# A change to a kernel

A Trainium2 kernel in Tile. Each change is traced through the code before it is run; then its result is given, and at the end why.

## The inputs

From the reference program:

~~~python
D_MODEL = 2048
BATCH = 1
SEQ = 256
DEPTH = 1
CHUNK = 64
N_MEM = 256
N_BRANCH = 3
D_CONV = D_MODEL // 2
CONV_WIDTH = 31
ATTN_HEAD_DIM = 64
D_ATTN = D_MODEL // 2
N_ATTN_HEADS = D_ATTN // ATTN_HEAD_DIM
LEFT_CHUNKS = 8
BAND = LEFT_CHUNKS + 1
MAX_REL = 256
N_MEM_HEADS = 4
D_MEM = D_MODEL // 2
MEM_HEAD_DIM = D_MEM // N_MEM_HEADS
D_FF = ((8 * D_MODEL // 3 + 255) // 256) * 256
FFN_CONV_WIDTH = 3
D_IN = 2 * D_CONV + 3 * D_ATTN + D_MEM + N_BRANCH * D_MODEL
SPLITS = (2 * D_CONV, 2 * D_CONV + 3 * D_ATTN, 2 * D_CONV + 3 * D_ATTN + D_MEM)
EPS = 1e-6
NEG_INF = -1e30
HEAD_DIM = 64
N_MIXERS = 4
HEADS_PER_MIXER = 8
GROUP_WIDTH = HEADS_PER_MIXER * HEAD_DIM
MIX_WIDTH = N_MIXERS * GROUP_WIDTH
N_HEADS_TOTAL = N_MIXERS * HEADS_PER_MIXER
SCALE = HEAD_DIM ** -0.5
REL_BUCKETS = 32
REL_MAX_DIST = 2048
DILATED_CONFIGS = ((128, 1), (512, 4), (2048, 16))
SWA_WINDOW = 128
SWA_KV_HEADS = 2
MOBA_BLOCK = 256
MOBA_TOPK = 3
NSA_KV_HEADS = 2
NSA_CMP_BLOCK = 32
def setup_inputs(seed=0):
    out = dict(first_inputs(seed))
    for name, value in second_inputs(seed + 1).items():
        if name != "x":
            out[name + "_2"] = value
    return out
def setup_inputs(seed=0):
    import zlib
    import numpy as np
    out = dict(_drawn_inputs(seed))
    spreads = {}
    factors = {'mem_norm_g': 7.987,
     'gate_b': 2.787,
     'conv_b': 2.804,
     'conv_ln_b': 5.496,
     'rel_bias': 4.691,
     'ffn_conv_b': 2.709,
     'norm1_g_2': 8.0,
     'norm2_g_2': 3.362,
     'nsa_pe_k_2': 8.0,
     'nsa_cmp_w1_k_2': 2.932,
     'nsa_cmp_w2_k_2': 2.779,
     'sinks_2': 64.0,
     'mix_norm_g_2': 8.0,
     'final_g_2': 7.968}
    for name, (base, spread) in spreads.items():
        noise = np.random.default_rng([zlib.crc32(name.encode()), seed]).standard_normal(out[name].shape)
        drawn = base * np.exp(spread * noise) if base else spread * noise
        out[name] = __import__('jax').numpy.asarray(drawn.astype(out[name].dtype))
    for name, factor in factors.items():
        out[name] = (out[name] * factor).astype(out[name].dtype)
    return out
~~~

## The kernel

This version passes the check below. Parts that the changes do not touch are left out, as marked.

~~~python
from collections import deque
from contextlib import ExitStack
import numpy as np
import concourse.bass as bass
import concourse.tile as tile
from concourse import mybir
from concourse.masks import make_identity
F32 = mybir.dt.float32
F32R = mybir.dt.float32r
AF = mybir.ActivationFunctionType
OP = mybir.AluOpType
AX = mybir.AxisListType
T = 256
D = 2048
NKT = D // 128
EPS = 1e-6
NEG = -1e30
# ... lines 18 to 26 left out
        self.before, self.after = before, after
        self.kk = max(1, 2048 // self.C)
        self.banks = None
class Kernel:
# ... lines 31 to 45 left out
        self.psum = ctx.enter_context(tc.tile_pool(name="psum", bufs=1, space=P))
        self.free_banks, self.bank_of = deque(range(8)), {}
        self.dram = ctx.enter_context(tc.tile_pool(name="dram", bufs=1, space=bass.MemoryType.DRAM))
        self.tmp = ctx.enter_context(tc.tile_pool(name="tmp", bufs=2))
# ... lines 50 to 62 left out
    def bank(self):
        b = self.free_banks.popleft()
        t = self.psum.tile([128, 512], F32, name=self.name("ps"), tag=f"ps{b}")
        self.bank_of[id(t)] = (b, t)
        return t
    def done(self, *ts):
        for t in ts:
            self.free_banks.append(self.bank_of.pop(id(t))[0])
# ... lines 71 to 89 left out
    def _load(self):
        src, n = self.loads[self.loaded]
        wt = self.U(ring=True)
# ... lines 93 to 98 left out
    def _split(self, c):
        n, off, width = c[:3]
        t, size = self.loads[n]
        wt = t[:, off:off + width]
# ... lines 103 to 117 left out
    def _mm(self, g, j, wh, wl):
        nc = self.nc
        first, last = j == 0, j == len(g.kts) - 1
# ... lines 121 to 126 left out
        for b in range(nb):
            ps = g.banks[b]
            if g.tm:
# ... lines 130 to 133 left out
                ts = slice(tt * 128, tt * 128 + 128)
# ... lines 135 to 173 left out
    def bg(self, q, fn):
        self.queues.setdefault(q, deque()).append(fn)
# ... lines 176 to 186 left out
    def flush(self, q, until=None):
        d = self.queues.get(q)
        while d and (until is None or until not in self.reached):
            d.popleft()()
# ... lines 191 to 196 left out
    def free(self, *ts):
        for t in ts:
            u, _, ring = self.unit_of.pop(id(t))
            (self.ring if ring else self.free_units).append(u)
            self.resize(0)
# ... lines 202 to 239 left out
        ps = self.bank()
# ... lines 241 to 249 left out
        st = {}
# ... lines 251 to 262 left out
    def small(self, shape, tag, bufs=2, dt=F32):
        return self.tmp.tile(shape, dt, name=self.name(tag), tag=tag, bufs=bufs)
    def rstd(self, ss, n, width):
        nc = self.nc
        r = self.small([128, 16], "rstd", 3)
        nc.scalar.activation(r[:, :width], ss, AF.Sqrt, bias=self.eps, scale=1.0 / n)
        nc.vector.reciprocal(r[:, :width], r[:, :width])
        return r
    def table(self, f):
        self.nc.scalar.activation(self.small([128, 1], "se", 4), self.eps, f)
    def to_fm(self, xs, kt, units, scale):
        nc = self.nc
        ps = self.bank()
# ... lines 276 to 289 left out
        for tt in range(2):
# ... lines 291 to 303 left out
    def load_norm(self, src, g, key):
        nc = self.nc
        st = {}
# ... lines 307 to 310 left out
        def norm(tt):
            x = st["x"][tt]
            sq = self.U()
            ss = self.small([128, 1], "ss", 4)
# ... lines 315 to 328 left out
    def copy(self, out, src, scale=None):
        self.turn = not getattr(self, "turn", False)
        if self.turn:
            if scale is None:
                self.nc.scalar.copy(out, src)
            else:
                self.nc.scalar.activation(out, src, AF.Identity, scale=scale)
        elif scale is None:
            self.nc.vector.tensor_copy(out, src)
        else:
            self.nc.vector.tensor_scalar(out, src, scale, None, op0=OP.mult)
    def out_to_fm(self, o, h, l, kt, scale=None, rev=True):
        nc = self.nc
        ps = self.bank()
# ... lines 343 to 360 left out
    def block1(self):
# ... lines 362 to 383 left out
        def square(n):
            sq = self.small([128, 512], "ev")
            c = n % 4 * 512
            nc.scalar.activation(sq, mem[n // 4][:, c:c + 512], AF.Square, accum_out=self.ss[:, n:n + 1])
        def mem_rstd():
            ss = self.small([128, 2], "ss2")
# ... lines 390 to 393 left out
        self.ss = self.ctile([128, 8], "ss0")
# ... lines 395 to 404 left out
        self.add(Gemm(wkv, mn, mk, cols=(0, 1024)))
# ... lines 406 to 437 left out
        def keep(key, scale=None, rev=False):
# ... lines 439 to 446 left out
        self.add(Gemm(wkv, mn2, mv, cols=(1024, 2048), tm=True, after=lambda: self.free_hl(self.mn)))
# ... lines 448 to 464 left out
        self.add(Gemm(w_in, xn, gt, cols=(1024, 2048)))
        self.add(Gemm(w_in, xn, a, cols=(0, 1024), after=after_a))
# ... lines 467 to 491 left out
                    self.bg("ev", lambda: nc.gpsimd.tensor_add(m, m, t))
# ... lines 493 to 497 left out
                        self.bg("ev", lambda: nc.vector.scalar_tensor_tensor(
                            l[:, s], m, 0.5, h[:, s].bitcast(F32), op0=OP.mult, op1=OP.subtract))
# ... lines 500 to 505 left out
        for order, (br, key, w, q) in enumerate(((1, "att", "w_attn_out", "attn"), (2, "mem", "w_mem_out", "attn"),
                                                 (0, "conv", "w_conv_out", "conv"))):
# ... lines 508 to 535 left out
        def after_o():
            self.free_hl(mhl)
            fm(1)
            ss = self.small([128, 2], "ss2")
            nc.vector.tensor_reduce(ss, self.ss.rearrange("p (t k) -> p t k", t=2), axis=AX.X, op=OP.add)
            r = self.rstd(ss, D, 2)
            def spread():
                rest = self.spread_tokens(r)
                def end():
# ... lines 545 to 554 left out
    def pipeline(self, q, items, lag, pad=0):
        end = max(n + (len(it) - 1) * lag for n, it in enumerate(items)) + 1
        for a in range(end):
            def go(a=a):
                for s in range(9, -1, -1):
                    n = a - s * lag
                    if 0 <= n < len(items) and s < len(items[n]):
                        items[n][s]()
            self.bg(q, go)
            for _ in range(pad):
                self.bg(q, lambda: None)
# ... lines 566 to 572 left out
    def head_stages(self, qf, kf, v, bias, G, n, sink=None, fin=None, last=False):
        nc = self.nc
        st = {}
        def scores():
# ... lines 577 to 586 left out
            for t, (s, bs) in enumerate(((slice(0, 128), slice(128, 256)), (slice(128, 384), slice(0, 256)))):
                nc.vector.tensor_tensor_reduce(p[:, s], sc[:, s], B[:, bs], op0=OP.add, op1=OP.max,
                                               scale=1.0, scalar=NEG, accum_out=mx[:, t:t + 1])
# ... lines 590 to 630 left out
        def done(G, grp):
            if grp == 0:
                self.H["att"] = [[self.U(F32R), self.U(F32R)]]
            h, l = self.H["att"][0]
            self.out_to_fm(G["o"], h, l, grp * 2)
# ... lines 636 to 713 left out
        st = {}
# ... lines 715 to 784 left out
    def ffn(self):
# ... lines 786 to 792 left out
        NB = (DFF + 1023) // 1024
# ... lines 794 to 808 left out
        def val(blk, nb):
            def evac(b, ps):
# ... lines 811 to 815 left out
                def go():
# ... lines 817 to 819 left out
                    if b == nb - 1:
                        self.free(u)
                self.bg("ev", go)
            return evac
        def gate(blk, nb):
            stages = [[] for _ in range(nb)]
            def evac(b, ps):
                if b == 0:
                    S["u"] = self.U()
                s = slice(b * 512, b * 512 + 512)
                u, L = S["u"], {}
                self.times(u[:, s], ps, self.Rh)
                def s0():
                    g = L["g"] = self.small([128, 512], "prob", 3)
                    conv(g, u[:, s], 44 + blk * 8 + b * 2)
                    if b == nb - 1:
                        self.free(u)
                def s1():
                    L["t"] = self.small([128, 512], "pts", 3)
                    nc.scalar.activation(L["t"], L["g"], AF.Tanh, scale=0.5)
                    nc.gpsimd.tensor_mul(L["g"], L["g"], S["val"][:, s])
                    if b == nb - 1:
                        self.free(S["val"])
                def s2():
# ... lines 844 to 846 left out
                    nc.scalar.activation(hid[blk][0][:, s], L["g"], AF.Copy, scale=0.5)
# ... lines 848 to 851 left out
                stages[b] = [s0, s1, s2, s3]
                if b == nb - 1:
                    self.pipeline("ev", stages, 1, 1)
                    self.bg("ev", lambda: self.reached.add(("hid", blk)))
            return evac
        def down(blk, cb):
            last = blk == NB - 1
            def evac(b, ps):
# ... lines 860 to 863 left out
                if last:
                    self.final1(tt, c)
            return evac
        def add_down(blk):
            kts = range(blk * 8, min(44, blk * 8 + 8))
            for cb in range(2):
                fin = None
                if cb == 1:
                    fin = lambda: (self.free(*hid[blk]), self.after_ffn() if blk == NB - 1 else None)
                def xh(j):
                    if j == 0:
                        self.flush("ev", ("hid", blk))
                    return self.xget([hid[blk]])(j)
                self.add(Gemm(wd, xh, down(blk, cb), kts=kts,
                              cols=(cb * 1024, cb * 1024 + 1024), tm=True, after=fin))
# ... lines 879 to 886 left out
    def prepare2(self):
# ... lines 888 to 890 left out
        self.mod = self.dram.tile([6, D], F32, name="mod", tag="mod")
        def vectors():
# ... lines 893 to 895 left out
            t = self.small([128, 16], "rstd", 3)
            nc.scalar.activation(t, self.col["c"], AF.Tanh, scale=0.5)
            nc.vector.scalar_tensor_tensor(self.col["c"], t, 1.0, self.col["c"], op0=OP.add, op1=OP.mult)
            nc.vector.tensor_scalar(self.col["c"], self.col["c"], 0.5, None, op0=OP.mult)
        def tables():
# ... lines 901 to 905 left out
            def rest():
                ps = self.bank()
# ... lines 908 to 917 left out
        def start(g):
            A[g] = self.U()
            nc.gpsimd.memset(A[g], 0.0)
            nc.gpsimd.dma_start(A[g][0:1, :], i["ada_b_2"][:, order[g] * D:order[g] * D + D])
        def use(g, kt, wt):
            if g == 0 and kt == 0:
                self.flush("norm", "c")
                start(0)
            a = A[g]
            nc.vector.scalar_tensor_tensor(a, wt, self.col["c"][:, kt:kt + 1], a, op0=OP.mult, op1=OP.add)
# ... lines 928 to 932 left out
        def total(g):
            a = A.pop(g)
            for k in range(4):
                ps = self.bank()
                s = slice(k * 512, k * 512 + 512)
                nc.tensor.matmul(ps[0:1, :], self.ones[:, 0:1], a[:, s], start=True, stop=True)
                nc.scalar.copy(a[0:1, s], ps[0:1, :])
                self.done(ps)
            nc.gpsimd.dma_start(self.mod[order[g]:order[g] + 1, :], a[0:1, :])
            self.free(a)
# ... lines 943 to 946 left out
        def second():
# ... lines 948 to 956 left out
            u = self.small([128, 16], "rstd", 3)
            nc.vector.tensor_reduce(u, t.rearrange("p (k e) -> p e k", e=16), axis=AX.X, op=OP.add)
            def rest():
                ps = self.bank()
                nc.tensor.matmul(ps[:, 0:16], self.ones, u, start=True, stop=True)
                nc.tensor.transpose(ps[0:16, 128:256], A2, self.ident)
                nc.scalar.copy(self.rc, ps[:, 0:16])
                v = self.small([128, 128], "ln")
                nc.scalar.copy(v[0:16, :], ps[0:16, 128:256])
# ... lines 966 to 974 left out
        for g in range(6):
            for kt in range(16):
                src = i["ada_w_2"][0, kt * 128:kt * 128 + 128, order[g] * D:order[g] * D + D]
                self.side.append((src, D, lambda wt, g=g, kt=kt: use(g, kt, wt)))
    def row(self, src):
        t = self.U()
        self.nc.gpsimd.dma_start(t, src.to_broadcast([128, D]) if len(src.shape) == 2 else src)
        return t
    def final1(self, tt, c):
        nc = self.nc
        if not hasattr(self, "hf"):
            self.flush("ada")
            self.flush("norm")
            self.fg = self.row(self.i["final_norm_g"].rearrange("(a n) -> a n", a=1))
            self.hf = [self.U(), self.U()]
            self.s2 = self.ctile([128, 16], "s2")
            self.xn, self.raw = self.hl_big(), []
        s, k = slice(c, c + 512), tt * 4 + c // 512
        o, f = self.h[tt][:, s], self.hf[tt][:, s]
        (nc.gpsimd if k in (4, 5, 6) else nc.vector).tensor_mul(f, o, self.fg[:, s])
        def squares():
            j1, j2 = self.small([128, 512], "ev"), self.small([128, 512], "ev")
            nc.scalar.activation(j1, o, AF.Square, accum_out=self.s2[:, k:k + 1])
            nc.scalar.activation(j2, f, AF.Square, accum_out=self.s2[:, 8 + k:9 + k])
        self.bg("ev", squares)
        def raw(kt):
            if kt % 8 == 0:
                self.raw.append(self.U())
            ps = self.bank()
# ... lines 1004 to 1007 left out
            for j in range(2):
                self.copy(self.low(kt + j), ps[:, j * 256:j * 256 + 256], self.col["A1"][:, kt + j:kt + j + 1])
# ... lines 1010 to 1015 left out
    def after_ffn(self):
# ... lines 1017 to 1020 left out
        self.flush("ev")
        self.flush("norm")
        ss = self.small([128, 4], "ss4")
        nc.vector.tensor_reduce(ss, self.s2.rearrange("p (t k) -> p t k", t=4), axis=AX.X, op=OP.add)
        v, z = ss[:, 0:2], ss[:, 2:4]
        w = self.small([128, 2], "ss2")
        nc.vector.tensor_scalar(ss, ss, 1.0 / D, None, op0=OP.mult)
# ... lines 1028 to 1031 left out
        r = self.small([128, 16], "rstd", 3)
        nc.scalar.activation(r[:, 0:4], ss, AF.Sqrt)
# ... lines 1034 to 1037 left out
        self.free(*self.h)
        self.free(self.fg)
        self.x = self.hf
        for tt in range(2):
            for c in range(0, D, 512):
                x = self.x[tt][:, c:c + 512]
                self.later("norm", 1, lambda tt=tt, x=x: nc.gpsimd.tensor_scalar(x, x, r[:, tt:tt + 1], None, op0=OP.mult))
        if "x1" in self.dbg:
            self.flush("norm")
            for tt in range(2):
                nc.sync.dma_start(self.dbg["x1"][tt * 128:tt * 128 + 128, :], self.x[tt])
    def parts1(self, kt):
# ... lines 1050 to 1054 left out
        for j in range(2):
            s = slice((kt + j) % 8 * 256, (kt + j) % 8 * 256 + 256)
# ... lines 1057 to 1060 left out
        if kt % 8 == 6:
            self.free(self.raw[kt // 8])
    def mixers(self):
# ... lines 1064 to 1071 left out
        def queries(o, ps):
            self.copy(self.rev(o), ps.rearrange("p (g t) -> p g t", t=128), 0.125)
        def twice(o, ps):
            for kv in range(2):
                for half in range(2):
                    self.copy(o[half * 64:half * 64 + 64, kv * 256:kv * 256 + 256], ps[kv * 64:kv * 64 + 64, :])
        def flip(o, src):
            n = src.shape[0]
            ps = self.bank()
            for tt in range(2):
                nc.tensor.transpose(ps[:, tt * n:tt * n + n], src[:, tt * 128:tt * 128 + 128], self.ident[:n, :n])
            self.copy(o, ps[:, :2 * n])
            self.done(ps)
        def d1(b, ps):
# ... lines 1086 to 1091 left out
            else:
                twice(k[:, 1024:1536], ps[:, 0:256])
                self.copy(q[:, 1024:1280], ps[:, 256:512])
        def d2(b, ps):
            q, k = unit("dq"), unit("dk")
            if b == 0:
                twice(k[:, 1536:2048], ps[:, 0:256])
                self.copy(q[:, 1280:1536], ps[:, 256:512])
            else:
                g = F["gfm"] = self.small([128, 256], "ln")
                self.copy(self.rev(g[0:24, :]), ps[0:24, 0:256].rearrange("p (g t) -> p g t", t=128))
        def gates():
            ps = self.bank()
# ... lines 1105 to 1108 left out
            nc.scalar.activation(g, ps[:, 0:48], AF.Tanh, scale=0.5)
# ... lines 1110 to 1117 left out
        def qk(key):
            def evac(b, ps):
# ... lines 1120 to 1122 left out
                else:
                    self.copy(o, ps)
            return evac
        def vals(off):
            def evac(b, ps):
                self.copy(unit("v")[:, off + b * 512:off + b * 512 + 512], ps)
            return evac
        def bqkv(b, ps):
# ... lines 1131 to 1133 left out
            else:
                twice(q[:, 1024:1536], ps[:, 0:256])
                self.copy(q[:, 1536:1792], ps[:, 256:512])
        def after_b():
# ... lines 1138 to 1140 left out
            self.mixer(1, lambda h: q[64 * (h % 2):64 * (h % 2) + 64, (h // 2) * 256:(h // 2) * 256 + 256],
                       lambda h: q[64 * (h % 2):64 * (h % 2) + 64, 1024 + (h // 4) * 256:1280 + (h // 4) * 256],
                       lambda h, t: gq(h // 4, t), lambda: self.free(q), sink=True)
# ... lines 1144 to 1152 left out
        self.add(Gemm(w, xn1, d1, cols=(3840, 4864)))
        self.every = 2
        self.add(Gemm(w, xn, d2, cols=(4864, 5144), after=after_d))
        self.add(Gemm(w, xn, qk("aq"), cols=(0, 1024)))
        self.add(Gemm(w, xn, vals(0), cols=(1024, 1536), tm=True,
                      after=lambda: plain(0, "aq", 0, lambda: self.free(F["aq"]))))
        self.add(Gemm(w, xn, qk("cq"), cols=(2304, 3328)))
        self.add(Gemm(w, xn, vals(1024), cols=(3328, 3840), tm=True,
                      after=lambda: plain(2, "cq", 1024, lambda: self.free(F["cq"], F["v"]))))
        self.add(Gemm(w, xn, bqkv, cols=(1536, 2304), after=after_b))
        assert not self.side
        mixed = self.mixed = {}
        def xo(j):
            mx = (3, 0, 2, 1)[j // 4]
            if j % 4 == 0:
                self.flush("attn", ("mixer", mx))
            h, l = mixed[mx]
            if j == 8 and part[0] == 1536:
                self.free(*self.pair0)
# ... lines 1172 to 1175 left out
        def rows():
            self.flush("ada")
            self.flush("norm")
            half(0)
            self.lg = self.bank()
# ... lines 1181 to 1187 left out
        def half(cb):
            M[cb] = self.U()
            for n, k in enumerate((2, 4)):
                nc.gpsimd.dma_start(M[cb][:, n * 1024:n * 1024 + 1024],
                                    self.mod[k:k + 1, cb * 1024:cb * 1024 + 1024].to_broadcast([128, 1024]))
        def evac_out(c0, w):
            def evac(b, ps):
# ... lines 1195 to 1197 left out
                s = slice(c0 + n, c0 + n + 512)
                o, m = self.x[tt][:, s], M[c0 // 1024]
                n = s.start % 1024
                t = self.small([128, 512], "ev")
# ... lines 1202 to 1204 left out
                def rest():
                    j = self.small([128, 512], "pts", 3)
                    nc.scalar.activation(j, o, AF.Square, accum_out=self.s2[:, k:k + 1])
# ... lines 1208 to 1212 left out
                if tt == 1 and s.stop == c0 + w:
                    for kt in range(c0 // 128, s.stop // 128, 2):
                        self.bg("out", lambda kt=kt: self.logits(kt))
                    if c0 == 0:
                        self.bg("out", lambda: (self.free(M[0]), sh2()))
# ... lines 1218 to 1220 left out
        def after_out():
            self.free(*self.pair)
            self.after_mix()
            self.free(M[1])
        wo = i["w_out_2"][0]
        for c0, c1 in ((0, 1024), (1024, 1536), (1536, D)):
            self.add(Gemm(wo, xo, evac_out(c0, c1 - c0), kts=kts, cols=(c0, c1), tm=True,
                          before=lambda c0=c0: begin(c0), after=after_out if c1 == D else None))
# ... lines 1229 to 1233 left out
    def mix_out(self, mx):
        nc, F = self.nc, self.F
        def norm():
            om = F["om", mx].rearrange("p (t c) -> p t c", t=4)
            ss = self.small([128, 2], "ss2")
            for tt in range(2):
                j = self.small([128, 512], "ev")
                nc.scalar.activation(j, om[:, tt, :], AF.Square, accum_out=ss[:, tt:tt + 1])
            r = self.rstd(ss, 512, 2)
            for tt in range(2):
                nc.vector.tensor_scalar(om[:, tt, :], om[:, tt, :], r[:, tt:tt + 1], None, op0=OP.mult)
        def out(j):
            if j == 0:
                first = mx in (3, 2)
                if first:
                    self.pair0 = getattr(self, "pair", None)
                    self.pair = (self.U(F32R), self.U(F32R))
                h, l = self.pair
# ... lines 1252 to 1255 left out
            self.out_to_fm(om[:, 0:2, j * 256:j * 256 + 256], h, l, j * 2,
                           scale=lambda k: self.col["mix_g"][:, mx * 4 + k:mx * 4 + k + 1])
            if j == 1:
                self.free(F["om", mx])
                self.reached.add(("mixer", mx))
        return [norm, lambda: None, lambda: out(0), lambda: out(1)]
    def mixer(self, mx, q, k, v, fin, sink=False):
# ... lines 1263 to 1265 left out
        for grp in range(2):
# ... lines 1267 to 1278 left out
            for n in range(4):
                h = grp * 4 + n
                items.append(self.head_stages(lambda h=h: q(h), lambda h=h: k(h), lambda t, h=h: v(h, t), bias, G, n,
                                              sink=self.sinks[:, h:h + 1] if sink else None,
                                              fin=fin1 if n == 3 else None, last=sink and h == 7))
# ... lines 1284 to 1286 left out
        self.pipeline("attn", items, 1 if sink else 2)
# ... lines 1288 to 1295 left out
    def nsa(self, F):
# ... lines 1297 to 1304 left out
        for kind, (ko, vo) in ((1, (1024, 1536)), (2, (1536, 1792))):
            for kv in range(2):
# ... lines 1307 to 1309 left out
                for n in range(4):
                    h = kv * 4 + n
                    b = slice((h % 2) * 64, (h % 2) * 64 + 64)
# ... lines 1313 to 1317 left out
        self.pipeline("attn", items, 2)
        def fin():
            self.flush("cmp")
            self.free(q, k)
# ... lines 1322 to 1324 left out
    def compressed(self, F):
        nc, i = self.nc, self.i
        st = {}
# ... lines 1328 to 1350 left out
        def hidden():
            ps = st["hid"] = self.bank()
            for n, key in enumerate("kv"):
# ... lines 1354 to 1356 left out
            x, u = self.small([128, 64], "gx", 1), self.small([128, 64], "gu", 1)
            x, u = x[:, 0:60], u[:, 0:60]
            nc.scalar.copy(x, ps[:, 0:60])
# ... lines 1360 to 1363 left out
            nc.scalar.activation(u, u, AF.Tanh, scale=0.7978845608028654)
# ... lines 1365 to 1374 left out
            self.free(st["w1v"])
        def second():
            ps = self.bank()
# ... lines 1378 to 1383 left out
            nc.scalar.activation(k[:, 0:30], ps[:, 0:30], AF.Copy, scale=0.5)
            vb = st["vb"] = st["w1k"][:, 0:512]
            nc.vector.memset(vb, 0.0)
            for kv in range(2):
                for h in range(4):
                    p = slice(h * 32, h * 32 + 32)
                    nc.scalar.activation(vb[p, kv * 256 + h * 64:kv * 256 + h * 64 + 64],
                                         ps[p, 64 + kv * 64:128 + kv * 64], AF.Copy, scale=0.5)
            self.done(ps)
        def scores():
            sc = [self.bank(), self.bank()]
            for half in range(2):
                b = slice(half * 64, half * 64 + 64)
# ... lines 1397 to 1413 left out
            nc.vector.tensor_reduce(m, s3, axis=AX.X, op=OP.max)
# ... lines 1415 to 1419 left out
            nc.vector.tensor_reduce(den, s3, axis=AX.X, op=OP.add)
# ... lines 1421 to 1425 left out
        def trans():
            pt = self.bank()
# ... lines 1428 to 1430 left out
            nc.scalar.copy(st["pt"], pt)
            self.done(pt)
        def values(kv):
            po = self.bank()
# ... lines 1435 to 1443 left out
        for f in (load, lambda: (blocks("k", 0), blocks("v", 512)), hidden, second, scores, trans,
                  lambda: values(0), lambda: (values(1), self.free(st["ws"], st["w1k"]))):
            bgc(f)
    def after_mix(self):
# ... lines 1448 to 1451 left out
        self.flush("out")
        ss = self.small([128, 2], "ss2")
        nc.vector.tensor_reduce(ss, self.s2[:, 0:8].rearrange("p (t k) -> p t k", t=2), axis=AX.X, op=OP.add)
        r = self.rstd(ss, D, 2)
        self.table(AF.Sigmoid)
        for tt in range(2):
# ... lines 1458 to 1460 left out
        nc.scalar.copy(t[0:16, :], self.lg[0:16, 0:256])
        self.done(self.lg)
        lg = self.bank()
        for tt in range(2):
# ... lines 1465 to 1467 left out
        for tt in range(2):
            e = slice(tt * 16, tt * 16 + 16)
# ... lines 1470 to 1472 left out
        for tt in range(2):
            h = self.h2[tt][:, 1024:D]
            nc.scalar.activation(h, h, AF.Copy, scale=r[:, tt:tt + 1])
            nc.gpsimd.tensor_add(h, h, self.sh2[:, 1024:D])
        self.free(self.sh2)
# ... lines 1478 to 1486 left out
        nc.vector.tensor_reduce(gs, p6, axis=AX.X, op=OP.max)
        eq, m = sm(32, "req"), sm(2, "rm")
        def pick(o, v, n, op=OP.is_equal):
            e = eq[:, 0:2 * n]
            nc.vector.tensor_reduce(m, v3(v, n), axis=AX.X, op=OP.max)
# ... lines 1492 to 1494 left out
            nc.vector.tensor_reduce(m, v3(e, n), axis=AX.X, op=OP.max)
# ... lines 1496 to 1504 left out
        rk = self.bank()
# ... lines 1506 to 1514 left out
        nc.vector.tensor_reduce(m, v3(comb, 16), axis=AX.X, op=OP.add)
        nc.vector.reciprocal(m, m)
        nc.vector.tensor_tensor(v3(comb, 16), v3(comb, 16), bc(m, 16), op=OP.mult)
        tot = self.bank()
        for tt in range(2):
            nc.tensor.matmul(tot[:, 0:16], self.ones, sel[:, tt * 16:tt * 16 + 16], start=tt == 0, stop=tt == 1)
        most = sm(1, "most")
        nc.vector.tensor_reduce(most, tot[:, 0:16], axis=AX.X, op=OP.max)
# ... lines 1523 to 1525 left out
        self.g2 = self.row(self.mod[5:6, :])
        self.resize(1)
        self.pool_share = 3
    def logits(self, kt):
        nc = self.nc
        ps = self.bank()
        t = self.small([128, 512], "prob", 3)
        for j in range(2):
            for tt in range(2):
                nc.tensor.transpose(ps[:, j * 256 + tt * 128:j * 256 + tt * 128 + 128],
                                    self.x[tt][:, (kt + j) * 128:(kt + j) * 128 + 128], self.ident)
        nc.scalar.copy(t, ps)
        self.done(ps)
        def mm():
            for j in range(2):
                nc.tensor.matmul(self.lg[0:16, 0:256], self.rw[:, (kt + j) * 16:(kt + j) * 16 + 16],
# ... lines 1542 to 1548 stand in the diff
            self.nc.vector.tensor_tensor(S[tt].rearrange("p (e s) -> p e s", s=64),
                                         self.pos_[:, e:e + 2].unsqueeze(2).to_broadcast([128, 2, 64]),
                                         self.iota.unsqueeze(1).to_broadcast([128, 2, 64]), op=OP.is_equal)
        return S
    def gather(self, j, a, b):
        nc = self.nc
        ps, XG = self.bank(), self.XG
# ... lines 1556 to 1561 left out
        def move():
            o, p = XG[:, a:b, j:j + 2, :], ps[:, :2 * n].rearrange("p (j e s) -> p e j s", j=2, s=64)
            nc.scalar.copy(o[:, :, :, 0:64], p)
# ... lines 1565 to 1567 left out
    def experts(self):
        nc, i = self.nc, self.i
        E = {}
        def after(q, n, f):
            for _ in range(n):
                self.bg(q, lambda: None)
            self.bg(q, f)
        def gate_up(e):
            st = E[e] = {}
            def mm(key, j, wh, wl):
# ... lines 1578 to 1584 stand in the diff
                    for w in (wh, wl):
                        nc.tensor.matmul(st[key], x, w[:, n * 512:n * 512 + 512], start=j + n == 0 and w is wh,
# ... lines 1587 to 1592 stand in the diff
                    if key == "u":
                        after("gu", 0, lambda: hidden(e))
                        after("gu", 1, lambda: parts(e))
            for key, w in (("g", "exp_w_gate_2"), ("u", "exp_w_up_2")):
                src = i[w][0, e].rearrange("(j p) n -> p j n", p=128)
                for j in range(0, 16, 4):
                    self.add_load(src[:, j:j + 4, :], 2048)
                    for n in range(2):
                        self.add_chunk(n * 1024, 1024, lambda wh, wl, key=key, j=j + 2 * n: mm(key, j, wh, wl))
        def take(e, key):
            st = E[e]
            t = self.small([128, 512], "prob", 3)
            self.copy(t, st[key])
            self.done(st[key])
            st[key] = t
        def fold(e, key):
            st = E[e]
            if key == "g":
                st["f"] = self.bank()
            n = "gu".index(key) * 256
            for j in range(4):
# ... lines 1614 to 1624 stand in the diff
            return w
        def turned(e, w):
# ... lines 1627 to 1633 stand in the diff
            st = E[e]
            ps = st["f"]
# ... lines 1636 to 1641 stand in the diff
        def parts(e):
            st = E[e]
            hl = st["hl"] = self.small([128, 512], "pts", 3, F32R)
            o = hl.rearrange("p (j c) -> p j c", j=4)
            h3 = st["hd"].rearrange("p (j c) -> p j c", j=4)
            nc.scalar.copy(o[:, :, 0:64], h3)
            nc.vector.tensor_sub(o[:, :, 64:128], h3, o[:, :, 0:64].bitcast(F32))
            self.reached.add(("hid", e))
        def down(e):
            src = i["exp_w_down_2"][0, e].rearrange("(p j) n -> p j n", j=4)
            def begin():
                st = E[e]
                self.flush("gu", ("hid", e))
                if e == 15:
                    self.fg = self.row(i["final_g_2"].rearrange("(a n) -> a n", a=1))
                st["o"] = {}
                if e % 2 == 0:
                    st["out"] = self.U()
            def mm(j, b, wh, wl):
                st = E[e]
                if j == 0:
                    st["o"][b] = self.bank()
# ... lines 1664 to 1670 stand in the diff
                t = E[e - e % 2]["out"][e % 2 * 64:e % 2 * 64 + 64, b * 512:b * 512 + 512]
                nc.scalar.copy(t, o[64:128, :])
                nc.vector.tensor_add(t, o[0:64, :], t)
                self.done(o)
            def rows(j, c, wh, wl):
                if j == 0 and c == 0:
                    begin()
                for n in range(2):
                    mm(j, c * 2 + n, wh[:, n * 512:n * 512 + 512], wl[:, n * 512:n * 512 + 512])
                if j == 3 and c == 1 and e % 2 == 1:
                    after("out", 3, lambda: None)
                    self.pipeline("out", [scatter(e - 1, tt, b) for tt in range(2) for b in range(4)], 1, 1)
            def columns(b, c, wh, wl):
                if b == 0 and c == 0:
                    begin()
# ... lines 1686 to 1692 stand in the diff
                    self.add_chunk(c * 1024, 1024,
                                   lambda wh, wl, n=n, c=c: (rows if e < 15 else columns)(n, c, wh, wl))
        def scatter(e, tt, b):
            s = slice(b * 512, b * 512 + 512)
            x = self.x[tt][:, s]
            st = {}
            def mm():
                ps = st["ps"] = self.bank()
                nc.tensor.matmul(ps, E[e]["ct"][:, tt * 128:tt * 128 + 128], E[e]["out"][:, s], start=True, stop=True)
                if tt == 1 and b == 3:
                    self.free(E[e]["out"])
            def mul():
                st["t"] = self.small([128, 512], "ev")
# ... lines 1706 to 1716 stand in the diff
            mv = {}
            def go(k):
                if k < 8:
                    mv[k] = self.gather(2 * k, a, b)
                if 1 <= k <= 8:
                    mv[k - 1]()
            for k in range(8):
                mm = self.chunks[n + k][3]
                def with_mm(wh, wl, mm=mm, k=k):
# ... lines 1726 to 1729 left out
                    mm(wh, wl)
# ... lines 1731 to 1737 left out
                gathered(n, 0, 1, True)
                gathered(n + 8, 1, 2, False)
            if e:
                n = len(self.chunks)
                down(e - 1)
                if e % 2 == 1 and e < 15:
                    gathered(n, 0, 2, False)
# ... lines 1745 to 1751 stand in the diff
        with self.tc.If(n > 64):
            over = self.small([128, 32], "raff", 1)
            nc.vector.tensor_scalar(over, self.pos_, 65.0, None, op0=OP.is_ge)
            nc.vector.tensor_mul(over, over, self.comb)
            cnt = self.small([128, 1], "most", 1)
            nc.vector.memset(cnt, 16.0)
            for kt in range(NKT):
                ps = self.bank()
# ... lines 1760 to 1762 left out
                nc.scalar.copy(hT[kt // 8][:, kt % 8 * 256:kt % 8 * 256 + 256], ps[:, 0:256])
                self.done(ps)
            def load(src):
                wt = wts.popleft()
                wts.append(wt)
                nc.sync.dma_start(wt.rearrange("p (j n) -> p j n", n=src.shape[2]), src)
                return wt
            with self.tc.For_i(0, 16, 1) as e:
# ... lines 1771 to 1777 left out
                nc.vector.tensor_reduce(c, eq.rearrange("p (t e) -> p t e", t=2), axis=AX.X, op=OP.add)
                nc.vector.tensor_scalar(cnt, cnt, -1.0, None, op0=OP.add)
                gu = {}
                for k in ("gate", "up"):
                    gu[k] = [self.bank() for _ in range(2)]
                    for j in range(0, NKT, 4):
                        wt = load(w[k][:, j:j + 4, :])
                        for a in range(4):
                            kt = j + a
                            for m in range(4):
                                nc.tensor.matmul(gu[k][m // 2][:, m % 2 * 256:m % 2 * 256 + 256],
                                                 wt[:, a * 512 + m * 128:a * 512 + m * 128 + 128],
                                                 hT[kt // 8][:, kt % 8 * 256:kt % 8 * 256 + 256],
                                                 start=kt == 0 and m % 2 == 0, stop=kt == NKT - 1, skip_group_check=True)
                for b in range(2):
                    t = self.small([128, 512], "ev")
                    o = hid[:, b * 512:b * 512 + 512]
                    nc.scalar.activation(t, gu["gate"][b], AF.Tanh, scale=0.5)
                    nc.vector.scalar_tensor_tensor(t, t, 1.0, gu["gate"][b], op0=OP.add, op1=OP.mult)
                    nc.vector.scalar_tensor_tensor(o, t, 0.5, gu["up"][b], op0=OP.mult, op1=OP.mult)
                    self.done(gu["gate"][b], gu["up"][b])
                for tt in range(2):
                    y = [self.bank() for _ in range(4)]
                    for m in range(4):
                        wt = load(w["down"][:, m:m + 1, :])
                        for b in range(4):
                            nc.tensor.matmul(y[b], hid[:, m * 256 + tt * 128:m * 256 + tt * 128 + 128],
                                             wt[:, b * 512:b * 512 + 512], start=m == 0, stop=m == 3)
                    for b in range(4):
                        t = self.small([128, 512], "ev")
                        s = slice(b * 512, b * 512 + 512)
                        nc.vector.tensor_mul(t, y[b], self.g2[:, s])
                        x = self.x[tt][:, s]
                        nc.vector.scalar_tensor_tensor(x, t, c[:, tt:tt + 1], x, op0=OP.mult, op1=OP.add)
                        self.done(y[b])
            for tt in range(2):
                for b in range(4):
                    t = self.small([128, 512], "ev")
                    nc.scalar.activation(t, self.x[tt][:, b * 512:b * 512 + 512], AF.Square,
                                         accum_out=self.s2[:, tt * 4 + b:tt * 4 + b + 1])
# ... lines 1818 to 1831 stand in the diff
    onehot = np.zeros((32, 384), np.float32)
    for c, x in enumerate(d):
        onehot[max(b for b, f in enumerate(first) if f <= max(x, 0)), c] = 1.0
    mask = np.zeros((32, 384), np.float32)
    mask[:, d < 0] = NEG
    times = ((d <= 128) * 1 + (d % 4 == 0) * 1 + (d % 16 == 0) * 1) * (d >= 0)
    mask[0:8] = np.where(times > 0, np.log(np.maximum(times, 1)), NEG)
# ... lines 1839 to 1846 left out
def body(tc, ins, out, dbg=None):
    with ExitStack() as ctx:
# ... lines 1849 to 1868 left out
        if "h1_in" in ins:
# ... lines 1870 to 1873 left out
            for src, n, use in k.side:
                wt = k.U()
                nc.sync.dma_start(wt, src)
                use(wt)
                k.free(wt)
            k.side = deque()
            k.flush("ada")
# ... lines 1881 to 1891 left out
def kernel(**inputs):
# ... lines 1893 to 1900 left out
    out = nc.dram_tensor("out_0_dram", [1, T, D], F32, kind="ExternalOutput").ap()
# ... lines 1902 to 1905 left out
~~~

## The check

Each version is built for the chip and then run in the instruction-level simulator with its race detector on. The run must end, and the outputs must be finite and agree with the reference within bounds. A version can fail by a data race, a semaphore race, a deadlock, NaN or inf, wrong values, a read of memory that it has not written, or a refusal by the build. The simulator fills memory that was never written with NaN and refuses most reads of bytes that still belong to an earlier tile. Tile gives a tile its slot at its first write; tiles of one tag take their slots in the order in which the code first writes them, while other ready work may be reordered; a deadlock over slots is found when the kernel is built.

## Change 1, to the kernel above

~~~diff
--- before.py
+++ after.py
@@ -1542,7 +1542,7 @@
                                  t[:, j * 256:j * 256 + 256], start=kt + j == 0, stop=kt + j == NKT - 1)
         self.bg("out", mm)
     def slots(self, blk):
-        t = self.small([128, 256], "slot", 2)
+        t = self.small([128, 256], "slot", 1)
         S = [t[:, 0:128], t[:, 128:256]]
         for tt in range(2):
             e = tt * 16 + blk * 2
@@ -1578,7 +1578,7 @@
                 if j == 0:
                     st[key] = self.bank()
                     if key == "g" and e % 2 == 0:
-                        wt = weights(e)
+                        wt = weights(e, e + 1)
                         after("gu", 3, lambda: turned(e, wt))
                 for n in range(2):
                     x = self.XG[:, e % 2, j + n, :]
@@ -1587,6 +1587,9 @@
                                          stop=j + n == 15 and w is wl)
                 if j == 0 and key == "g" and e % 2 == 1 and e < 15:
                     self.S = self.slots(e // 2 + 1)
+                if e == 15 and key == "u" and j == 8:
+                    wt = weights(e, e)
+                    after("gu", 3, lambda: turned(e, wt))
                 if j == 14:
                     after("gu", 0, lambda: take(e, key))
                     after("gu", 4, lambda: fold(e, key))
@@ -1614,11 +1617,11 @@
                 nc.tensor.matmul(st["f"][:, n + j * 64:n + j * 64 + 64],
                                  st[key].rearrange("s (p j) -> s j p", j=4)[:, j, :], self.fold2,
                                  start=True, stop=True)
-        def weights(e):
+        def weights(*pair):
             w = self.small([128, 256], "bias", 3)
             for tt in range(2):
-                for n in range(2):
-                    k = tt * 16 + e + n
+                for n, e in enumerate(pair):
+                    k = tt * 16 + e
                     nc.vector.tensor_scalar(w[:, tt * 128 + n * 64:tt * 128 + n * 64 + 64], self.iota,
                                             self.pos_[:, k:k + 1], self.comb[:, k:k + 1],
                                             op0=OP.is_equal, op1=OP.mult)
@@ -1627,7 +1630,7 @@
             pt = self.bank()
             for tt in range(2):
                 nc.tensor.transpose(pt[:, tt * 128:tt * 128 + 128], w[:, tt * 128:tt * 128 + 128], self.ident)
-            ct = E[e]["ct"] = self.small([128, 256], "ct")
+            ct = E[e]["ct"] = self.small([128, 256], "ct", 3)
             nc.scalar.copy(ct, pt[:, 0:256])
             self.done(pt)
         def hidden(e):
@@ -1636,6 +1639,8 @@
             t = self.small([128, 256], "ln")
             hd = st["hd"] = self.small([128, 256], "bias", 3)
             nc.scalar.activation(t, ps[:, 0:256], AF.Tanh, scale=0.5)
+            if e == 15:
+                self.table(AF.Sqrt)
             nc.vector.scalar_tensor_tensor(t, t, 1.0, ps[:, 0:256], op0=OP.add, op1=OP.mult)
             nc.vector.scalar_tensor_tensor(hd, t, 0.5, ps[:, 256:512], op0=OP.mult, op1=OP.mult)
             self.done(ps)
@@ -1664,7 +1669,7 @@
                 for w in (wh, wl):
                     nc.tensor.matmul(st["o"][b], st["hl"][:, j * 128:j * 128 + 128], w,
                                      start=j == 0 and w is wh, stop=j == 3 and w is wl)
-                if j == 3:
+                if j == 3 and e < 15:
                     self.bg("out", lambda: give(b))
             def give(b):
                 o = E[e]["o"][b]
@@ -1686,7 +1691,36 @@
                 for n in range(2):
                     mm(c * 2 + n, b, wh[:, n * 512:n * 512 + 512], wl[:, n * 512:n * 512 + 512])
                 if c == 1:
-                    self.pipeline("out", [scatter(e - 1, tt, b) for tt in range(2)], 1)
+                    for f in last(b):
+                        self.bg(f"end{b}", f)
+            def last(b):
+                s = slice(b * 512, b * 512 + 512)
+                x = [self.x[tt][:, s] for tt in range(2)]
+                ps, t = [None] * 2, [None] * 2
+                def take():
+                    t[0] = self.small([128, 512], "prob", 3)
+                    nc.scalar.copy(t[0], E[e]["o"][b])
+                    self.done(E[e]["o"][b])
+                def sums():
+                    for tt in range(2):
+                        ts = slice(tt * 128, tt * 128 + 128)
+                        ps[tt] = self.bank()
+                        nc.tensor.matmul(ps[tt], E[e - 1]["ct"][0:64, ts], E[e - 1]["out"][0:64, s], start=True, stop=False)
+                        nc.tensor.matmul(ps[tt], E[e]["ct"][:, ts], t[0], start=False, stop=True)
+                    for tt in range(2):
+                        t[tt] = self.small([128, 512], "ev")
+                        nc.vector.tensor_mul(t[tt], ps[tt], self.g2[:, s])
+                    self.done(*ps)
+                    if b == 3:
+                        self.free(E[e - 1]["out"])
+                def adds():
+                    for tt in range(2):
+                        (nc.vector if b == 3 or tt else nc.gpsimd).tensor_add(x[tt], x[tt], t[tt])
+                def squares():
+                    for tt in range(2):
+                        j = self.small([128, 512], "pts", 3)
+                        nc.scalar.activation(j, x[tt], AF.Square, accum_out=self.s2[:, tt * 4 + b:tt * 4 + b + 1])
+                return take, sums, adds, squares
             for n in range(4):
                 self.add_load(src[:, n:n + 1, :] if e < 15 else src[:, :, n * 512:n * 512 + 512], 2048)
                 for c in range(2):
@@ -1706,11 +1740,8 @@
                 nc.vector.tensor_mul(st["t"], st["ps"], self.g2[:, s])
                 self.done(st["ps"])
             def add():
-                (nc.vector if e == 14 and b % 2 else nc.gpsimd).tensor_add(x, x, st["t"])
-            def square():
-                j = self.small([128, 512], "pts", 3)
-                nc.scalar.activation(j, x, AF.Square, accum_out=self.s2[:, tt * 4 + b:tt * 4 + b + 1])
-            return [mm, mul, add] + ([square] if e == 14 else [])
+                nc.gpsimd.tensor_add(x, x, st["t"])
+            return [mm, mul, add]
         def new_block():
             self.XG = self.big.tile([128, 2, 16, 128], F32R, name=self.name("xg"), tag="big")
         def gathered(n, a, b, lead):
@@ -1745,7 +1776,8 @@
         down(15)
     def overflow(self):
         nc, i = self.nc, self.i
-        self.flush("out")
+        for q in ("out", "end0", "end1", "end2", "end3"):
+            self.flush(q)
         n = nc.values_load(self.most[0:1, 0:1], min_val=0, max_val=T)
         self.resize(-len(self.ring))
         hT, hid, wts = [self.U(), self.U()], self.U(), deque(self.U() for _ in range(3))
@@ -1818,14 +1850,18 @@
         self.free(*hT, hid, *wts)
     def finish(self):
         nc, i = self.nc, self.i
-        for tt in range(2):
-            x, ss = self.x[tt], self.small([128, 1], "ss", 4)
-            nc.vector.tensor_reduce(ss, self.s2[:, tt * 4:tt * 4 + 4], axis=AX.X, op=OP.add)
-            r = self.rstd(ss, D, 1)
-            for c in range(0, D, 1024):
-                s = slice(c, c + 1024)
-                nc.vector.scalar_tensor_tensor(x[:, s], x[:, s], r[:, 0:1], self.fg[:, s], op0=OP.mult, op1=OP.mult)
-                nc.sync.dma_start(self.out[tt * 128:tt * 128 + 128, s], x[:, s])
+        ss = self.small([128, 2], "ss2")
+        nc.vector.tensor_reduce(ss, self.s2[:, 0:8].rearrange("p (t k) -> p t k", t=2), axis=AX.X, op=OP.add)
+        r = self.rstd(ss, D, 2)
+        for tt, c, n in ((0, 0, 1024), (0, 1024, 512), (0, 1536, 512), (1, 0, 1024), (1, 1024, 1024)):
+            s = slice(c, c + n)
+            x, k = self.x[tt][:, s], r[:, tt:tt + 1]
+            if tt == 0 and c == 1024:
+                nc.scalar.activation(x, x, AF.Copy, scale=k)
+                nc.gpsimd.tensor_mul(x, x, self.fg[:, s])
+            else:
+                nc.vector.scalar_tensor_tensor(x, x, k, self.fg[:, s], op0=OP.mult, op1=OP.mult)
+            nc.sync.dma_start(self.out[tt * 128:tt * 128 + 128, s], x)
 def constants():
     d = 255 - np.arange(384)
     first = [0, 1, 2, 3, 4, 5, 6, 7, 8, 9, 10, 11, 12, 13, 14, 15, 16, 22, 30, 40, 54, 73, 99, 134, 182, 246]
~~~

### Trace

1. Hunks in order.
   - `slots`: tag `slot` goes from 2 buffers to 1.
   - `mm` in `gate_up`: `weights(e, e + 1)`, and a new `weights(e, e)` plus `turned` at e=15, key "u", j=8.
   - `weights`: takes a tuple. The `ct` tag goes from 2 to 3 buffers.
   - `hidden`: `self.table(AF.Sqrt)` for e=15 (tag `se`).
   - Down `mm`: no `give` for e=15.
   - `columns`: `last(b)` on queues `end0` to `end3` replaces `scatter(14)`. Tags `prob`, `ev`, `pts`, and two banks in `sums`.
   - `scatter`: loses `square` and the vector add.
   - `overflow`: flushes five queues.
   - `finish`: one joint rstd, and five pieces of x.

2. Slot, one buffer. Does a rewrite wait on a reader traced later? `self.S = self.slots(e // 2 + 1)` runs at odd e, key g, j=0. For e=1 the old S is read by gathers on `gathered(n, 0, 1, True)` and `gathered(n + 8, 1, 2, False)`. Each covers eight chunks, together the 16 chunks of gate_up(0) (2 keys x 4 loads x 2). For e=3 the old S was read on down(0)'s eight chunks by `gathered(n, 0, 2, False)`, long before. The trailing `move` reads `ps`, not S. All old readers are traced before the new write, so the write merely waits for them. Closed on the printed lines. Space: one slot tile less and one ct tile more, both [128, 256] F32, net zero.

3. Names in `weights`. `for n, e in enumerate(pair)` binds a local e; the column is `tt * 128 + n * 64` and k is `tt * 16 + e`, as before for (e, e+1). `wt` in `mm` is local to one call, and the two branches never meet in one call. j takes 0, 2, ..., 14, so j=8 occurs once. For (15, 15) both halves of w hold expert 15's weights.

4. Does `E[15]["ct"]` exist before `sums`? At u, j=8, queue "gu" receives three empties and `turned`. `take`, `fold`, `hidden` and `parts` follow at j=14. `begin` runs `self.flush("gu", ("hid", e))` for e=15, and `parts` adds that mark, so `turned` has already run. For e=14 the same flush came one expert earlier. `ct` order is 12, 14, 15 in three slots.

5. Tag `bias`, three slots. Near the end the order is hd13, w14, hd14, w15, hd15. w15 may need hd13's slot, whose reader `parts(13)` is traced before gate_up(15). hd15 may need w14's, whose reader `turned(14)` is traced in gate_up(14). No wait on a later instruction.

6. Arithmetic of `sums`. `hl` holds high parts in columns 0:64 and low parts in 64:128 for each j, so o15 rows 0:64 and 64:128 are the two partial sums. `E[e]["ct"][:, ts]` repeats expert 15's weights over both halves, so K=128 adds them. `E[e - 1]["ct"][0:64, ts]` is expert 14, and `E[e - 1]["out"][0:64, s]` holds give(14). Rows 64:128 of that tile are never written, and no longer read. The result equals the old scatter.

7. PSUM for the pair: start=True, K=64 writes all 128 output partitions and 512 columns; start=False, K=128 then adds to the same columns. The Trainium skill says matmuls start and complete in program order and that `first_mm` clears the bank for the quadrants written. It warns that different row tiles must not write one bank at the same time. Here rows 0:64 lie inside the 128-row array of the second, so the two share row groups and are not two disjoint row tiles. Operands are F32, both at start partition 0.

8. Is give(14, b) traced before `sums(b)`, now that they sit on different queues? Queue "out" at the end of down(13): about three gives remaining, then 4 empties, then 10 trips x 2 = 20, so 27. With one pop per chunk: 1 after the last chunk leaves 26, gate_up(15) leaves 10, six chunks of down(14) leave 4. Chunk j=3, c=0 adds two gives and pops one: 5. The next adds two and pops one: 6, namely two old entries and g0 to g3.

9. Continue: chunk (0,0) pops one old entry. Chunk (0,1) adds end0 and pops the other, with `take(0)`. Chunk (1,0) pops g0 and `sums(0)`. If queues are visited in insertion order, "out" was made before "end0", so g0 comes first, though only just. Then g1 falls at (1,1), g2 at (2,0) beside `sums(1)`, and g3 at (2,1). Later columns have margin. The stepping lines 176 to 186 are left out, so the rate and the visiting order cannot be confirmed. Any leftover is flushed in `overflow` with "out" first.

10. Banks. Around (1,0): g1 to g3's three, o15[1] one, `sums` two: six of eight. Around `turned(15)`, early in down(14): u, f, two of o14, one scatter bank and pt: six. No empty deque.

11. Tag `ev` has two slots: `sums(b)` fills both and `adds(b)` reads them. The steps alternate sums(0), adds(0), sums(1), adds(1), each a chunk apart, and the flush finishes one end queue before the next. The scatter trips on "out" end before `sums(0)`. Tag `prob`: t[0] follows g15 and u15, already read by `fold`. Closed.

12. Tag `pts`: squares of b=1 may follow hl15 in the three slots, and hl15 is read until column 3's matmuls. Can that cycle? Those matmuls do not depend on any square. A square that lacks a slot may wait while other engines' ready work is issued. The removed `square` used the same tag, and the wait ends when the matmuls end.

13. `E[14]["out"]` is freed once, in `sums` with b=3, after both its matmuls; `scatter(14)`, which used to free it, is gone. Overflow takes its six units after flushing end3. Each e=15 bank is freed in `take` instead of `give`.

14. Squares and `finish`. `squares` writes s2 columns tt*4+b, eight in all, after `adds` on the same x; the removed stage wrote the same ones. `finish` reduces them as t=2, k=4 into ss[128, 2], and `rstd` with width 2 matches. The pieces cover 0:1024, 1024:1536, 1536:2048 for tt=0 and two of 1024 for tt=1. `activation` Copy with an AP scale, then `gpsimd.tensor_mul` on SBUF, are legal: GpSimd touches no PSUM. fg is loaded in `begin` of e=15. `table(AF.Sqrt)` writes a scratch `se` tile from eps, after the Tanh.

15. Weighing: no printed line gives a certain fault. The riskiest new access is `sums(0)` reading `E[14]["out"][0:64, s]`, which rests on "out" being served before "end0". The count in steps 8 and 9 closes it for one pop per queue and chunk in insertion order. A different pace in the unseen step would show as a read of unwritten memory. The forecast is a pass.

Verdict before the run: it passes the check (chance of passing: 80 in 100).

### Result

The version passed the check.

## Why change 1 passed

A near version deadlocked:

~~~text
DeadlockException: Deadlock detected!
Tile ct3278_25662 (needed by I-25663, InstTensorCopy from kernel.py::1634) is waiting for a slot of tag 'ct' of pool 'tmp' (bufs=2); all of that tag's slots are held by ct3066_24718, ct3192_25283.
Tile ps3285_25685 (needed by I-25686, InstMatmult from kernel.py::1735) is waiting for a slot of tag 'ps4' of pool 'psum' (bufs=1); all of that tag's slots are held by ps3277_25659.
If the tiles on a line above must be live at the same time, raise bufs= for their tag or give some of them another tag.
  line 1938, in kernel: with tile.TileContext(nc) as tc:
~~~

From that version to this one:

~~~diff
--- before.py
+++ after.py
@@ -1543,5 +1543,5 @@
         self.bg("out", mm)
     def slots(self, blk):
-        t = self.small([128, 256], "slot", 2)
+        t = self.small([128, 256], "slot", 1)
         S = [t[:, 0:128], t[:, 128:256]]
         for tt in range(2):
@@ -1631,5 +1631,5 @@
             for tt in range(2):
                 nc.tensor.transpose(pt[:, tt * 128:tt * 128 + 128], w[:, tt * 128:tt * 128 + 128], self.ident)
-            ct = E[e]["ct"] = self.small([128, 256], "ct")
+            ct = E[e]["ct"] = self.small([128, 256], "ct", 3)
             nc.scalar.copy(ct, pt[:, 0:256])
             self.done(pt)
~~~

With two slots, `ct` could not have taken a third tile this early. The change adds `turned(15)`. Its four "gu" entries stand behind `fold(15, "g")`, so at one pop per chunk it runs on the first chunk of down(14). By the same count ten "out" entries of expert 12's scatter are left as that chunk begins, five trips, so two or three of its eight matmuls are still to be traced, by whether the chunk pops "out" or "gu" first. These read `E[12]["ct"]`, and `E[14]["ct"]` is needed until the end. Three `ct` tiles are thus live at once, and `self.small([128, 256], "ct", 3)` gives each its slot.

The near version had two. Its message shows `nc.scalar.copy(ct, pt[:, 0:256])` waiting for `ct`, both slots held, likely by 12 and 14. The scatter matmul waits for `ps4`, held by `ps3277`, likely the `pt` of that copy. The copy needs ct12 released; ct12's remaining readers need the bank that the copy frees. That closes the cycle.

The rule is in the message and in the given slot rule: a tile gets its slot at its first write, and tiles live together need that many buffers. The `slot` line gives back one tile of equal size, so the net growth is zero; that space required it is likely, not run.

On a chip. No chip run of this version is shown, and a pass in the simulator leaves that open.

The trace in hindsight. The forecast was right. Step 4 holds the deciding line, "`ct` order is 12, 14, 15 in three slots", but does not say that 12 is still being read when 15 is first written. Its own counts give this: ten entries left in step 8, `turned(15)` early in down(14) in step 10. The final step instead named `sums(0)` after give(14) as the riskiest access. Steps 8 and 9 rest on the left-out stepping lines; the pass settles that doubt for this schedule, along with the `pts` wait of step 12 and the single `slot` buffer of step 2.

To carry over. When a change adds one more tile of a rotating tag, count the tiles still read by work queued but not yet traced at its first write, and check whether the evacuation waiting for that slot holds a PSUM bank those readers need.
